# A change to a kernel

A Trainium2 kernel in Tile. Each change is traced through the code before it is run; then its result is given, and at the end why.

## The inputs

From the reference program:

~~~python
D_MODEL = 2048
BATCH = 1
SEQ = 256
DEPTH = 1
MLA_HEADS = 16
MLA_Q_RANK = 512
MLA_KV_RANK = 256
MLA_NOPE_DIM = 128
MLA_ROPE_DIM = 64
MLA_V_DIM = 128
ROPE_THETA = 10000.0
SWA_Q_HEADS = 32
SWA_KV_HEADS = 4
SWA_HEAD_DIM = 64
SWA_GROUP = SWA_Q_HEADS // SWA_KV_HEADS
WINDOW = 128
BLOCK = 128
REL_BUCKETS = 32
REL_MAX_DIST = 128
D_FF = 5632
CONV_WIDTH = 3
N_BRANCHES = 2
EPS = 1e-6
MLA_WIDTH = MLA_HEADS * MLA_V_DIM
SWA_WIDTH = SWA_Q_HEADS * SWA_HEAD_DIM
SWA_KV_WIDTH = SWA_KV_HEADS * SWA_HEAD_DIM
IN_SPLITS = (MLA_Q_RANK, MLA_KV_RANK, MLA_ROPE_DIM, SWA_WIDTH, SWA_KV_WIDTH, SWA_KV_WIDTH, N_BRANCHES * D_MODEL)
IN_COLS = MLA_Q_RANK + MLA_KV_RANK + MLA_ROPE_DIM + SWA_WIDTH + 2 * SWA_KV_WIDTH + N_BRANCHES * D_MODEL
HEAD_DIM = 128
GRID_W = 64
Q_BLOCK = 128
A_Q_HEADS = 8
A_KV_HEADS = 2
A_GROUP = A_Q_HEADS // A_KV_HEADS
B_HEADS = 8
WIN_ROWS_MAX = 8
WIN_COLS = 16
A_WIDTH = A_Q_HEADS * HEAD_DIM
B_WIDTH = B_HEADS * HEAD_DIM
D_FF_2 = 4 * D_MODEL
def setup_inputs(seed=0):
    out = dict(first_inputs(seed))
    for name, value in second_inputs(seed + 1).items():
        if name != "x":
            out[name + "_2"] = value
    return out
def setup_inputs(seed=0):
    import zlib
    import numpy as np
    out = dict(_drawn_inputs(seed))
    spreads = {}
    factors = {'ffn_conv_b': 8.0,
     'q_norm_2': 8.0,
     'k_norm_2': 8.0,
     'pre_ple_norm_2': 7.006,
     'post_ple_norm_2': 2.73,
     'rel_pos_bias_2': 6.293}
    for name, (base, spread) in spreads.items():
        noise = np.random.default_rng([zlib.crc32(name.encode()), seed]).standard_normal(out[name].shape)
        drawn = base * np.exp(spread * noise) if base else spread * noise
        out[name] = __import__('jax').numpy.asarray(drawn.astype(out[name].dtype))
    for name, factor in factors.items():
        out[name] = (out[name] * factor).astype(out[name].dtype)
    return out
~~~

## The kernel

This version passes the check below. Parts that the changes do not touch are left out, as marked.

~~~python
import math
from contextlib import ExitStack
import numpy as np
import concourse.bass as bass
import concourse.tile as tile
from concourse import mybir
from concourse._compat import with_exitstack
F32 = mybir.dt.float32
F32R = mybir.dt.float32r
I32 = mybir.dt.int32
AF = mybir.ActivationFunctionType
ALU = mybir.AluOpType
AX = mybir.AxisListType
P = 128
T = 256
D = 2048
NEG = -1.0e30
POOL = True
WARM = 0
EPS = 1e-6
GRID_W = 64
def _wst(w):
    k, n = w.shape
    kt, nt = k // P, n // P
    a = w.reshape(kt, P, nt, P).transpose(2, 1, 0, 3)
    if kt >= 8:
        return a.reshape(nt, P, kt // 8, 8 * P).transpose(0, 2, 1, 3).reshape(-1, P, 8 * P)
    g = 8 // kt
    return a.reshape(nt // g, g, P, kt * P).transpose(0, 2, 1, 3).reshape(-1, P, 8 * P)
def _act(w, nw, kp):
    k, n = w.shape
    a = w.reshape(k // P // kp, kp, P, n // nw, nw).transpose(3, 0, 2, 1, 4)
    return a.reshape(-1, P, kp * nw)
_SWA_PERM = [h for i in range(8) for h in (i, 8 + i)] + [h for i in range(8) for h in (16 + i, 24 + i)]
def _layout(inp):
# ... lines 36 to 63 left out
    up = f["ffn_w_up"][0].reshape(D, 2, 44, P).transpose(0, 2, 1, 3).reshape(D, 2 * 5632)
# ... lines 65 to 93 left out
    o["c_t5m"] = np.tile(np.where(valid, 0.0, NEG).astype(np.float32), (32, 1))
# ... lines 95 to 102 left out
    C = np.concatenate([np.cos(row), np.cos(row), np.cos(col), np.cos(col)], 1)
    S = np.concatenate([-np.sin(row), np.sin(row), -np.sin(col), np.sin(col)], 1)
# ... lines 105 to 109 left out
    o["c_win"] = np.tile(win, (1, 4))
    return {k: np.ascontiguousarray(v) for k, v in o.items()}
@with_exitstack
def two_blocks(ctx: ExitStack, tc: tile.TileContext, a, out):
    nc = tc.nc
    big = ctx.enter_context(tc.tile_pool(name="big", bufs=1))
    wp = ctx.enter_context(tc.tile_pool(name="wp", bufs=3))
    cst = ctx.enter_context(tc.tile_pool(name="cst", bufs=1))
    wk = ctx.enter_context(tc.tile_pool(name="wk", bufs=2))
    sm = ctx.enter_context(tc.tile_pool(name="sm", bufs=5))
    pmm = ctx.enter_context(tc.tile_pool(name="pmm", bufs=4, space=bass.MemoryType.PSUM))
    paux = ctx.enter_context(tc.tile_pool(name="paux", bufs=4, space=bass.MemoryType.PSUM))
    dr = ctx.enter_context(tc.tile_pool(name="dr", bufs=1, space=bass.MemoryType.DRAM))
    def tT(name, dt=F32R):
        return big.tile([P, 2, 16, T], dt, tag="T", name=name, bufs=3)
    def tA(name, shape=(P, 2, D)):
        return big.tile(list(shape), F32, tag="A", name=name, bufs=2)
    def tQ(name, shape=(P, D), dt=F32):
        return big.tile(list(shape), dt, tag="Q", name=name, bufs=2)
    def tS(name, shape, dt=F32):
        return big.tile(list(shape), dt, tag="S", name=name, bufs=2)
    def mm_ps(name):
        return pmm.tile([P, 512], F32, tag="mm", name=name)
    def aux_ps(name):
        return paux.tile([P, 512], F32, tag="aux", name=name)
    def small(n, name):
        return sm.tile([P, n], F32, tag=f"sm{n}", name=name)
    ident = cst.tile([P, P], F32, tag="ident", name="ident")
    nc.gpsimd.dma_start(out=ident, in_=a["c_ident"])
    def piece(ap, n, pool=False):
        st = wp.tile([P, n], F32, tag="wst", name="wst")
        nc.sync.dma_start(out=st, in_=ap)
        hi = wp.tile([P, n], F32R, tag="whi", name="whi")
        lo = wp.tile([P, n], F32R, tag="wlo", name="wlo")
        nc.scalar.copy(hi, st)
        (nc.gpsimd if pool else nc.vector).tensor_tensor(out=lo, in0=st, in1=hi.bitcast(F32), op=ALU.subtract)
        return hi, lo
    def wst_first(name, kt, xT, evac):
        xh, xl = xT
        ps = [mm_ps(f"ps_{name}_f{i}") for i in range(4)]
        for g in range(kt // 2):
            hi, lo = piece(a[name + "_f"][g], 8 * P, POOL)
            for j in range(2):
                k = 2 * g + j
                for i in range(4):
                    o = (j * 4 + i) * P
                    wh, wl = hi[:, o:o + P], lo[:, o:o + P]
                    nc.tensor.matmul(ps[i][:, :T], lhsT=wh, rhs=xh[:, k], start=k == 0, stop=False)
                    nc.tensor.matmul(ps[i][:, :T], lhsT=wl, rhs=xh[:, k], start=False, stop=False)
                    nc.tensor.matmul(ps[i][:, :T], lhsT=wh, rhs=xl[:, k], start=False, stop=k == kt - 1)
        for i in range(4):
            evac(i, ps[i][:, :T])
    def wst_tiles(name, tiles, kt, xT, evac, base=0):
        xh, xl = xT
        if kt >= 8:
            for i in tiles:
                ps = mm_ps(f"ps_{name}{i}")
                for h in range(kt // 8):
                    hi, lo = piece(a[name][(i - base) * (kt // 8) + h], 8 * P)
                    for k in range(8):
                        kk = h * 8 + k
                        wh, wl = hi[:, k * P:(k + 1) * P], lo[:, k * P:(k + 1) * P]
                        nc.tensor.matmul(ps[:, :T], lhsT=wh, rhs=xh[:, kk], start=kk == 0, stop=False)
                        nc.tensor.matmul(ps[:, :T], lhsT=wh, rhs=xl[:, kk], start=False, stop=False)
                        nc.tensor.matmul(ps[:, :T], lhsT=wl, rhs=xh[:, kk], start=False, stop=kk == kt - 1)
                evac(i, ps[:, :T])
                yield
        else:
            g = 8 // kt
            for pc in range(len(tiles) // g):
                hi, lo = piece(a[name][pc], 8 * P)
                for j in range(g):
                    i = pc * g + j
                    ps = mm_ps(f"ps_{name}{i}")
                    for k in range(kt):
                        o = (j * kt + k) * P
                        wh, wl = hi[:, o:o + P], lo[:, o:o + P]
                        nc.tensor.matmul(ps[:, :T], lhsT=wh, rhs=xh[:, k], start=k == 0, stop=False)
                        nc.tensor.matmul(ps[:, :T], lhsT=wh, rhs=xl[:, k], start=False, stop=False)
                        nc.tensor.matmul(ps[:, :T], lhsT=wl, rhs=xh[:, k], start=False, stop=k == kt - 1)
                    evac(i, ps[:, :T])
                    yield
    def act_panels(name, panels, nw, kp, kt, k0, k1, xT, evac, koff=0):
        xh, xl = xT
        for pn in panels:
            ps = [mm_ps(f"ps_{name}{pn}_{t}") for t in range(2)]
            for g in range(k0 // kp, k1 // kp):
                hi, lo = piece(a[name][pn * (kt // kp) + g], kp * nw)
                jt = [(j, t) for j in range(kp) for t in range(2)]
                if (g + 1) * kp == k1:
                    jt.sort(key=lambda v: v[1])
                for j, t in jt:
                    k = g * kp + j
                    wh, wl = hi[:, j * nw:(j + 1) * nw], lo[:, j * nw:(j + 1) * nw]
                    if True:
                        sh, sl = xh[:, k - koff, t * P:(t + 1) * P], xl[:, k - koff, t * P:(t + 1) * P]
                        nc.tensor.matmul(ps[t][:, :nw], lhsT=sh, rhs=wh, start=k == k0, stop=False)
                        nc.tensor.matmul(ps[t][:, :nw], lhsT=sh, rhs=wl, start=False, stop=False)
                        nc.tensor.matmul(ps[t][:, :nw], lhsT=sl, rhs=wh, start=False, stop=k == k1 - 1)
            for t in range(2):
                evac(pn, t, ps[t][:, :nw])
            yield
    def act_first(panels, kt, xT):
        xh, xl = xT
        ps = [[mm_ps(f"ps_{name}{pn}_{t}") for t in range(2)] for name, pn, _, _ in panels]
        for g in range(kt // 2):
            for (name, pn, nw, _), pst in zip(panels, ps):
                hi, lo = piece(a[name][pn * (kt // 2) + g], 2 * nw, POOL)
                for j in range(2):
                    k = 2 * g + j
                    wh, wl = hi[:, j * nw:(j + 1) * nw], lo[:, j * nw:(j + 1) * nw]
                    for t in range(2):
                        sh, sl = xh[:, k, t * P:(t + 1) * P], xl[:, k, t * P:(t + 1) * P]
                        nc.tensor.matmul(pst[t][:, :nw], lhsT=sh, rhs=wh, start=k == 0, stop=False)
                        nc.tensor.matmul(pst[t][:, :nw], lhsT=sh, rhs=wl, start=False, stop=False)
                        nc.tensor.matmul(pst[t][:, :nw], lhsT=sl, rhs=wh, start=False, stop=k == kt - 1)
        for (_, pn, nw, evac), pst in zip(panels, ps):
            for t in range(2):
                evac(pn, t, pst[t][:, :nw])
    def run(gen):
        for _ in gen:
            pass
    def weave(main, filler, per):
        fl = iter(filler)
        acc = 0.0
        for _ in main:
            acc += per
            while acc >= 1:
                next(fl, None)
                acc -= 1
        for _ in fl:
            pass
    def rsqrt(ss, n, cols, out=None):
        v = small(cols, "v")
        y = small(cols, "y") if out is None else out
        t = small(cols, "t")
        u = small(cols, "u")
        nc.vector.tensor_scalar(out=v, in0=ss, scalar1=1.0 / n, scalar2=EPS, op0=ALU.mult, op1=ALU.add)
        nc.vector.tensor_scalar(out=y.bitcast(I32), in0=v.bitcast(I32), scalar1=-0.5, scalar2=1597463007.0,
                                op0=ALU.mult, op1=ALU.add)
        nc.vector.tensor_scalar(out=u, in0=v, scalar1=-0.5, scalar2=None, op0=ALU.mult)
        for it in range(3):
            if cols <= 2:
                for c in range(cols):
                    s = slice(c, c + 1)
                    nc.vector.scalar_tensor_tensor(out=t[:, s], in0=y[:, s], scalar=y[:, s], in1=u[:, s],
                                                   op0=ALU.mult, op1=ALU.mult)
            else:
                nc.vector.tensor_tensor(out=t, in0=y, in1=y, op=ALU.mult)
                nc.vector.tensor_tensor(out=t, in0=t, in1=u, op=ALU.mult)
            nc.vector.scalar_tensor_tensor(out=y, in0=t, scalar=1.5, in1=y, op0=ALU.add, op1=ALU.mult)
        return y
    def gain(name, n=D):
        g = tQ(f"g_{name}", (P, n))
        nc.gpsimd.dma_start(out=g, in_=a[name].partition_broadcast(P))
        return g
    def split_to(hi, lo, src):
        nc.scalar.copy(hi, src)
        nc.vector.tensor_tensor(out=lo, in0=src, in1=hi.bitcast(F32), op=ALU.subtract)
    def transpose_split(src, n, hiT, loT, t):
        for g in range(0, n, 4):
            m = min(4, n - g)
            tp = aux_ps("tp")
            for j in range(m):
                nc.tensor.transpose(tp[:, j * P:(j + 1) * P], src[:, (g + j) * P:(g + j + 1) * P], ident)
            v = tp[:, :m * P].rearrange("p (j q) -> p j q", j=m)
            split_to(hiT[:, g:g + m, t * P:(t + 1) * P], loT[:, g:g + m, t * P:(t + 1) * P], v)
    def scaled_split(hT, k, src, g):
        nc.scalar.activation(hT[:, 0, k], src, AF.Copy, scale=g)
        nc.vector.scalar_tensor_tensor(out=hT[:, 1, k], in0=src, scalar=g, in1=hT[:, 0, k].bitcast(F32),
                                       op0=ALU.mult, op1=ALU.subtract)
    def row_stats(x, bc=True):
        ss = cst.tile([P, 2, 4], F32, tag="ss", name="ssx", bufs=2)
        for t in range(2):
            for c in range(4):
                junk = wk.tile([P, 512], F32, tag="p", name="junk", bufs=3)
                nc.scalar.activation(junk, x[:, t, c * 512:(c + 1) * 512], AF.Square, accum_out=ss[:, t, c:c + 1])
        s2 = small(2, "s2")
        nc.vector.tensor_reduce(out=s2, in_=ss, axis=AX.X, op=ALU.add)
        r = cst.tile([P, 2], F32, tag="r", name="r", bufs=2)
        rsqrt(s2, D, 2, out=r)
        if not bc:
            return r, None
        rp = aux_ps("rp")
        for t in range(2):
            nc.tensor.matmul(rp[:, t * P:(t + 1) * P], lhsT=r[:, t:t + 1].to_broadcast([P, P]), rhs=ident,
                             start=True, stop=True)
        R = tQ("R", (P, T))
        nc.vector.tensor_copy(R, rp[:, :T])
        return r, R
    def residual(x, y, ss, gi=None, hT=None):
        if WARM:
            warm()
        s2 = small(2, "s2")
        nc.vector.tensor_reduce(out=s2, in_=ss, axis=AX.X, op=ALU.add)
        r = small(2, "r2")
        rsqrt(s2, D, 2, out=r)
        for c in range(8):
            sl = slice(c * 256, (c + 1) * 256)
            for t in range(2):
                nc.vector.scalar_tensor_tensor(out=x[:, t, sl], in0=y[:, t, sl], scalar=r[:, t:t + 1],
                                               in1=x[:, t, sl], op0=ALU.mult, op1=ALU.add)
            if hT is not None:
                tp = aux_ps("tp")
                for k in range(2):
                    for t in range(2):
                        nc.tensor.transpose(tp[:, k * T + t * P:k * T + (t + 1) * P],
                                            x[:, t, (2 * c + k) * P:(2 * c + k + 1) * P], ident)
                for k in range(2):
                    kt = 2 * c + k
                    scaled_split(hT, kt, tp[:, k * T:(k + 1) * T], gpre[:, gi, kt:kt + 1])
    def warm():
        ps = aux_ps("warm")
        for i in range(WARM):
            nc.tensor.matmul(ps, lhsT=ident, rhs=wz, start=True, stop=True)
    def stats(tag):
        return cst.tile([P, 2, 4], F32, tag="ss", name=f"ss{tag}", bufs=2)
    gpre = cst.tile([P, 5, 16], F32, tag="gpre", name="gpre")
    nc.scalar.dma_start(out=gpre, in_=a["g_pre"])
    xT = tA("xT", (P, 16, T))
    x = tA("x")
    hT = tT("hT")
    hp = (hT[:, 0], hT[:, 1])
    for c in range(8):
        nc.scalar.dma_start(out=xT[:, 2 * c:2 * c + 2], in_=a["xT"][:, 2 * c:2 * c + 2])
        for k in (2 * c, 2 * c + 1):
            scaled_split(hT, k, xT[:, k], gpre[:, 0, k:k + 1])
    for t in range(2):
        nc.gpsimd.dma_start(out=x[:, t], in_=a["x"][t * P:(t + 1) * P, :])
    r1, R1 = row_stats(x)
    causal = cst.tile([P, T], F32, tag="mask", name="causal")
    nc.gpsimd.dma_start(out=causal, in_=a["c_causal"])
    rk = cst.tile([P, 2, T], F32, tag="tab", name="rk")
    rope = rk[:, 0].rearrange("p (t c d) -> p t c d", t=2, c=2)
    krT = rk[:, 1]
    nc.gpsimd.dma_start(out=rope, in_=a["c_rope"])
    relt = wk.tile([32, 32], F32, tag="p", name="relt", bufs=3)
    nc.gpsimd.dma_start(out=relt, in_=a["rel_table"])
    t5 = wk.tile([32, 384], F32, tag="p", name="t5", bufs=3)
    nc.gpsimd.dma_start(out=t5, in_=a["c_t5"])
    t5m = wk.tile([32, 384], F32, tag="pT", name="t5m")
# ... lines 351 to 353 left out
    bsb = wk.tile([32, 384], F32, tag="bias", name="bsb")
    nc.vector.tensor_tensor(out=bsb, in0=bps[:32, :384], in1=t5m, op=ALU.add)
    bdr = dr.tile([32, 384], F32, name="bdr")
    nc.gpsimd.dma_start(out=bdr, in_=bsb)
    sink = cst.tile([P, 32], F32, tag="sink", name="sink")
    nc.gpsimd.dma_start(out=sink, in_=a["swa_sinks"].partition_broadcast(P))
    nsink = cst.tile([P, 32], F32, tag="nsink", name="nsink")
# ... lines 361 to 363 left out
    def latent_norm(ps, n, gt, dst, t):
        junk = wk.tile([P, 512], F32, tag="p", name="junk", bufs=3)
        ss = small(1, "s1")
        nc.scalar.activation(junk[:, :n], ps, AF.Square, scale=r1[:, t:t + 1], accum_out=ss)
        r = rsqrt(ss, n, 1)
        nc.vector.tensor_tensor(out=r, in0=r, in1=r1[:, t:t + 1], op=ALU.mult)
        cn = wk.tile([P, 512], F32, tag="pT", name="cn")
        nc.vector.scalar_tensor_tensor(out=cn[:, :n], in0=ps, scalar=r, in1=gt, op0=ALU.mult, op1=ALU.mult)
        transpose_split(cn, n // P, dst[:, 0], dst[:, 1], t)
    gq = wk.tile([P, 512], F32, tag="bias", name="gq")
    nc.gpsimd.dma_start(out=gq, in_=a["mla_q_norm"].partition_broadcast(P))
    gkv = wk.tile([P, 256], F32, tag="bias", name="gkv")
    nc.gpsimd.dma_start(out=gkv, in_=a["mla_kv_norm"].partition_broadcast(P))
    def ev_cq(pn, t, ps):
        latent_norm(ps, 512, gq, cqT, t)
    def ev_ckv(pn, t, ps):
        latent_norm(ps[:, :256], 256, gkv, ckvT, t)
        kr = wk.tile([P, 64], F32, tag="bias", name="kr")
        nc.scalar.activation(kr, ps[:, 256:320], AF.Copy, scale=r1[:, t:t + 1])
        t1 = wk.tile([P, 2, 64], F32, tag="p", name="kr1", bufs=3)
        t2 = wk.tile([P, 2, 64], F32, tag="pT", name="kr2")
# ... lines 385 to 389 left out
        tp = aux_ps("krtp")
# ... lines 391 to 393 left out
    def rev(v):
        return v.rearrange("p (b q) -> p b q", b=2)[:, :, ::-1]
    def fwd(v):
        return v.rearrange("p (b q) -> p b q", b=2)
    qs = tA("qs", (P, 16, T))
    kvs = tS("kvs", (P, 2, 2, T))
    def ev_ks(i, ps):
        nc.vector.tensor_tensor(out=kvs[:, 0, i], in0=ps, in1=R1, op=ALU.mult)
    def ev_vs(pn, t, ps):
        nc.scalar.activation(kvs[:, 1, t], ps, AF.Copy, scale=r1[:, t:t + 1])
    def ev_qs(i, ps):
        nc.vector.scalar_tensor_tensor(out=rev(qs[:, i]), in0=fwd(ps), scalar=0.125, in1=fwd(R1),
                                       op0=ALU.mult, op1=ALU.mult)
# ... lines 407 to 410 left out
    def ev_gate(i, ps):
        nc.vector.tensor_tensor(out=gT[:, i], in0=ps, in1=R1, op=ALU.mult)
    def swa():
        st = {}
        def scores(i):
            bt = wk.tile([P, 2, T], F32, tag="bias", name="bt")
# ... lines 417 to 424 left out
            for e in range(2):
# ... lines 426 to 431 left out
                p = wk.tile([P, 512], F32, tag="p", name="p", bufs=3)
# ... lines 433 to 455 left out
        def pv(i):
            pp = st.pop(i)
            po_ = aux_ps("pv")
            for e in range(2):
# ... lines 460 to 462 left out
                pT = wk.tile([P, 512], F32, tag="pT", name="pT")
# ... lines 464 to 491 left out
    def ev_qn(i, ps):
        nc.scalar.copy(qn[:, i], ps)
    def ev_kn(i, ps):
        nc.vector.tensor_copy(kn[:, i], ps)
    def ev_va(pn, t, ps):
        nc.scalar.copy(va[:, t, pn * 512:(pn + 1) * 512], ps)
    def ev_qr(pn, t, ps):
        t1 = wk.tile([P, 8, 64], F32, tag="p", name="qr1", bufs=3)
        t2 = wk.tile([P, 8, 64], F32, tag="pT", name="qr2")
# ... lines 501 to 503 left out
        s1 = rope[:, t, 1, 32:].unsqueeze(1).to_broadcast([P, 8, 32])
# ... lines 505 to 509 left out
        tp = aux_ps("qrtp")
# ... lines 511 to 520 left out
    def mla():
        st = {}
        def scores(h):
# ... lines 524 to 530 left out
            p = wk.tile([P, 512], F32, tag="p", name="p", bufs=3)
# ... lines 532 to 543 left out
        def pv(h):
            p = st.pop(h)
            tp = aux_ps("ptp")
            for j in range(3):
                nc.tensor.transpose(tp[:, j * P:(j + 1) * P], p[:, j * P:(j + 1) * P], ident)
            pT = wk.tile([P, 512], F32, tag="pT", name="pT")
            nc.scalar.copy(pT[:, :384], tp[:, :384])
            po = aux_ps("pv")
            nc.tensor.matmul(po[:, 0:256], lhsT=va[:, 0, h * P:(h + 1) * P], rhs=pT[:, 0:256], start=True, stop=False)
            nc.tensor.matmul(po[:, 128:256], lhsT=va[:, 1, h * P:(h + 1) * P], rhs=pT[:, 256:384],
                             start=False, stop=True)
            nc.vector.tensor_copy(qn[:, h], po[:, :T])
# ... lines 556 to 561 left out
    def ev_swa(i, ps):
        nc.vector.tensor_tensor(out=gT[:, 16 + i], in0=ps, in1=gT[:, 16 + i], op=ALU.mult)
# ... lines 564 to 567 left out
    mT = tT("mT")
    def ev_mla(i, ps):
        m = wk.tile([P, T], F32, tag="p", name="m", bufs=3)
        nc.vector.tensor_tensor(out=m, in0=ps, in1=gT[:, i], op=ALU.mult)
        nc.gpsimd.tensor_tensor(out=m, in0=m, in1=gT[:, 16 + i], op=ALU.add)
        split_to(mT[:, 0, i], mT[:, 1, i], m)
# ... lines 574 to 578 left out
    ss = stats("a")
    def make_ev(y, ss, g, acc, last):
        def ev(pn, t, ps):
            sl = slice(pn * 512, (pn + 1) * 512)
            if not last:
                if acc:
                    nc.vector.tensor_tensor(out=y[:, t, sl], in0=ps, in1=y[:, t, sl], op=ALU.add)
                else:
                    nc.scalar.copy(y[:, t, sl], ps)
                return
            junk = wk.tile([P, 512], F32, tag="p", name="junk", bufs=3)
            if acc:
                nc.vector.tensor_tensor(out=y[:, t, sl], in0=ps, in1=y[:, t, sl], op=ALU.add)
                nc.scalar.activation(junk, y[:, t, sl], AF.Square, accum_out=ss[:, t, pn:pn + 1])
                nc.gpsimd.tensor_tensor(out=y[:, t, sl], in0=y[:, t, sl], in1=g[:, sl], op=ALU.mult)
            else:
                nc.scalar.activation(junk, ps, AF.Square, accum_out=ss[:, t, pn:pn + 1])
                nc.vector.tensor_tensor(out=y[:, t, sl], in0=ps, in1=g[:, sl], op=ALU.mult)
        return ev
    g = gain("norm_mix_post")
    run(act_panels("w_out", range(4), 512, 2, 16, 0, 16, (mT[:, 0], mT[:, 1]), make_ev(y, ss, g, False, True)))
    hT = tT("hT2")
    residual(x, y, ss, 1, hT)
    r2, R2 = row_stats(x)
    hp = (hT[:, 0], hT[:, 1])
    cw = cst.tile([P, 3, 44], F32, tag="cw", name="cw")
    nc.gpsimd.dma_start(out=cw, in_=a["conv_w"])
    cb = cst.tile([P, 44], F32, tag="cb", name="cb")
    nc.gpsimd.dma_start(out=cb, in_=a["conv_b"])
    y = tA("yf")
    ss = stats("b")
    g = gain("norm_ffn_post")
    def ffn_up(blk, gt, base):
        hold = {}
        def ev(i, ps):
            j = i // 2
            if i % 2 == 0:
                av = wk.tile([P, T], F32, tag="pT", name="av")
                nc.vector.tensor_tensor(out=av, in0=ps, in1=R2, op=ALU.mult)
                c = wk.tile([P, T], F32, tag="p", name="c", bufs=3)
                nc.scalar.activation(c, av, AF.Identity, bias=cb[:, j:j + 1], scale=cw[:, 2, j:j + 1])
                nc.vector.scalar_tensor_tensor(out=c[:, 1:], in0=av[:, :T - 1], scalar=cw[:, 1, j:j + 1],
                                               in1=c[:, 1:], op0=ALU.mult, op1=ALU.add)
                nc.vector.scalar_tensor_tensor(out=c[:, 2:], in0=av[:, :T - 2], scalar=cw[:, 0, j:j + 1],
                                               in1=c[:, 2:], op0=ALU.mult, op1=ALU.add)
                nc.scalar.activation(c, c, AF.Gelu_apprx_tanh)
                nc.gpsimd.tensor_tensor(out=c, in0=c, in1=R2, op=ALU.mult)
                hold[j] = c
            else:
                c = hold.pop(j)
                nc.vector.tensor_tensor(out=c, in0=ps, in1=c, op=ALU.mult)
                split_to(gt[:, 0, j - base], gt[:, 1, j - base], c)
        lo = 2 * blk[0]
        if lo == 0:
            wst_first("w_up", 16, hp, ev)
            lo = 4
        run(wst_tiles("w_up", range(lo, 2 * blk[1]), 16, hp, ev, base=4))
    def down(name, kt, blk, gt, first, last):
        run(act_panels(name, range(4), 512, 2, kt, blk[0], blk[1], (gt[:, 0], gt[:, 1]),
                       make_ev(y, ss, g, not first, last), koff=blk[0]))
    def blocked_ffn(blocks, up, dn_name, kt):
        gts = {}
        for b, blk in enumerate(blocks):
            gts[b] = tT("gb")
            up(blk, gts[b], blk[0])
            if b >= 1:
                down(dn_name, kt, blocks[b - 1], gts.pop(b - 1), b == 1, False)
        b = len(blocks) - 1
        down(dn_name, kt, blocks[b], gts.pop(b), False, True)
    blocked_ffn([(0, 16), (16, 32), (32, 44)], ffn_up, "w_down", 44)
    hT = tT("hT3")
    residual(x, y, ss, 2, hT)
    r3, R3 = row_stats(x)
    hp = (hT[:, 0], hT[:, 1])
    win = cst.tile([P, T], F32, tag="mask", name="win")
    nc.gpsimd.dma_start(out=win, in_=a["c_win"])
    axial = cst.tile([P, 2, 2, P], F32, tag="tab", name="axial")
    nc.gpsimd.dma_start(out=axial, in_=a["c_axial"])
    gqk = tS("gqk", (P, 2, P))
    nc.gpsimd.dma_start(out=gqk[:, 0], in_=a["q_norm_2"].partition_broadcast(P))
# ... lines 659 to 662 left out
    qb, kb, qka, vaa = big3[:, 0:8], big3[:, 8:16], big3[:, 16:26], big3[:, 26:28]
    vb = tQ("vb", (P, 2, 1024))
    ssq = cst.tile([P, 2, 10], F32, tag="ssq", name="ssq")
    def ev_qkva(pn, t, ps):
# ... lines 667 to 671 left out
        junk = wk.tile([P, 512], F32, tag="p", name="junk", bufs=3)
# ... lines 673 to 680 left out
    def rope_a(t):
# ... lines 682 to 686 left out
        for h0, nh in ((0, 4), (4, 4), (8, 2)):
            v = rv[:, h0:h0 + nh]
            t1 = wk.tile([P, 4, P], F32, tag="p", name="ra1", bufs=3)
            t2 = wk.tile([P, 4, P], F32, tag="pT", name="ra2")
# ... lines 691 to 699 left out
            for j in range(nh):
                nc.tensor.transpose(tp[:, j * P:(j + 1) * P], t1[:, j], ident)
            nc.scalar.copy(qka[:, h0:h0 + nh, t * P:(t + 1) * P],
                           tp[:, :nh * P].rearrange("p (j q) -> p j q", j=nh))
    act_first([("w_qkva", 0, 512, ev_qkva), ("w_qkva", 1, 512, ev_qkva)], 16, hp)
    run(act_panels("w_qkva", [2], 512, 2, 16, 0, 16, hp, ev_qkva))
    def ev_qkb(i, ps):
        if i < 8:
            nc.vector.scalar_tensor_tensor(out=rev(qb[:, i]), in0=fwd(ps), scalar=hsc, in1=fwd(R3),
                                           op0=ALU.mult, op1=ALU.mult)
        else:
            nc.vector.tensor_tensor(out=kb[:, i - 8], in0=ps, in1=R3, op=ALU.mult)
    def ev_vb(pn, t, ps):
        nc.scalar.activation(vb[:, t, pn * 512:(pn + 1) * 512], ps, AF.Copy, scale=r3[:, t:t + 1])
    oT = tT("oT")
    def attend(h, q, k, v, bias, dst):
# ... lines 716 to 718 left out
        p = wk.tile([P, 2, T], F32, tag="p", name="p", bufs=3)
# ... lines 720 to 737 left out
        tp = aux_ps("ptp")
        for kt in range(2):
            for b in range(2):
                nc.tensor.transpose(tp[:, (kt * 2 + b) * P:(kt * 2 + b + 1) * P], p[:, b, kt * P:(kt + 1) * P], ident)
        pT = wk.tile([P, 2, T], F32, tag="pT", name="pT")
        nc.scalar.copy(pT.rearrange("p a q -> p (a q)"), tp)
        po = aux_ps("pv")
        for kt in range(2):
# ... lines 746 to 751 left out
    def pipeline(gens):
        prev = None
        for gn in gens:
            next(gn)
            if prev is not None:
                next(prev)
            prev = gn
            yield
        next(prev)
        yield
    def att_a():
        return pipeline(attend(h, qka[:, h], qka[:, 8 + h // 4], lambda t, h=h: vaa[:, t, (h // 4) * P:(h // 4 + 1) * P],
                               None, h) for h in range(8))
    def win_bias(h):
        bt = wk.tile([P, 2, T], F32, tag="bias", name="wb")
        W = 127
        for b in range(2):
            for r in range(2):
                src = bass.AP(tensor=a["rpb"].tensor, offset=h * 15 * W + (6 - 2 * b + r) * W,
                              ap=[[1, 64], [W, 4], [1, 64]])
                nc.gpsimd.dma_start(out=bt[r * 64:(r + 1) * 64, b].rearrange("p (a c) -> p a c", a=4), in_=src)
            nc.gpsimd.tensor_tensor(out=bt[:, b], in0=bt[:, b], in1=win, op=ALU.add)
        return bt
    def att_b():
        return pipeline(attend(h, qb[:, h], kb[:, h], lambda t, h=h: vb[:, t, h * P:(h + 1) * P],
                               win_bias(h), 8 + h) for h in range(8))
# ... lines 778 to 780 left out
    ss = stats("c")
    op = (oT[:, 0], oT[:, 1])
    weave(att_b(), act_panels("w_o_2", range(4), 512, 2, 16, 0, 8, op, make_ev(y, ss, None, False, False)), 0.5)
    g = gain("post_mix_norm_2")
    run(act_panels("w_o_2", range(4), 512, 2, 16, 8, 16, op, make_ev(y, ss, g, True, True)))
    hT = tT("hT4")
    residual(x, y, ss, 3, hT)
    r4, R4 = row_stats(x)
    hp = (hT[:, 0], hT[:, 1])
    y = tA("yp")
    ss = stats("d")
    g = gain("post_mlp_norm_2")
    def mlp_up(blk, gt, base):
        def ev(i, ps):
            r = wk.tile([P, T], F32, tag="p", name="r", bufs=3)
            nc.vector.scalar_tensor_tensor(out=r, in0=ps, scalar=0.0, in1=R4, op0=ALU.max, op1=ALU.mult)
            nc.vector.tensor_tensor(out=r, in0=r, in1=r, op=ALU.mult)
            split_to(gt[:, 0, i - base], gt[:, 1, i - base], r)
        lo = blk[0]
        if lo == 0:
            wst_first("w_up_2", 16, hp, ev)
            lo = 4
        run(wst_tiles("w_up_2", range(lo, blk[1]), 16, hp, ev, base=4))
    blocked_ffn([(0, 16), (16, 32), (32, 48), (48, 64)], mlp_up, "w_down_2", 64)
    e = tT("e", F32).rearrange("p a b q -> p (a b q)")[:, :2 * D].rearrange("p (t d) -> p t d", t=2)
    pst = tS("pst", (P, 2, T))
    nc.gpsimd.dma_start(out=pst, in_=a["pT"])
    psp = tS("psp", (P, 2, 2, T), F32R)
    split_to(psp[:, 0], psp[:, 1], pst)
    def ev_pp(pn, t, ps):
        nc.vector.tensor_copy(e[:, t, pn * 512:(pn + 1) * 512], ps)
    run(act_panels("w_pp", range(4), 512, 2, 2, 0, 2, (psp[:, 0], psp[:, 1]), ev_pp))
    hT = tT("hT5")
    residual(x, y, ss, 4, hT)
    r5, _ = row_stats(x, False)
    hp = (hT[:, 0], hT[:, 1])
    ss = stats("e")
    g = gain("post_ple_norm_2")
    def ev_pg(pn, t, ps):
        sl = slice(pn * 512, (pn + 1) * 512)
        s = wk.tile([P, 512], F32, tag="p", name="s", bufs=3)
        nc.scalar.activation(s, ps, AF.Sigmoid, scale=r5[:, t:t + 1])
        nc.vector.tensor_tensor(out=e[:, t, sl], in0=e[:, t, sl], in1=s, op=ALU.mult)
        nc.scalar.activation(s, e[:, t, sl], AF.Square, accum_out=ss[:, t, pn:pn + 1])
        nc.gpsimd.tensor_tensor(out=e[:, t, sl], in0=e[:, t, sl], in1=g[:, sl], op=ALU.mult)
    act_first([("w_pg", 0, 512, ev_pg), ("w_pg", 1, 512, ev_pg)], 16, hp)
    run(act_panels("w_pg", range(2, 4), 512, 2, 16, 0, 16, hp, ev_pg))
    residual(x, e, ss)
    for t in range(2):
        nc.sync.dma_start(out=out[t * P:(t + 1) * P, :], in_=x[:, t])
def kernel(**inputs):
    import concourse.bacc as _bacc
    from concourse.bass_utils import run_bass_kernel_spmd as _run
    data = _layout(inputs)
    nc = _bacc.Bacc("TRN2", target_bir_lowering=False, num_devices=1)
    arrays, aps = {}, {}
    for name, v in data.items():
        arrays[f"in_{name}_dram"] = v
        aps[name] = nc.dram_tensor(f"in_{name}_dram", v.shape, mybir.dt.from_np(v.dtype), kind="ExternalInput").ap()
    out = nc.dram_tensor("out_0_dram", (T, D), F32, kind="ExternalOutput").ap()
    with tile.TileContext(nc, schedule_with_timeline_sim=True) as tc:
        two_blocks(tc, aps, out)
    r = _run(nc, [arrays], core_ids=[0])
    return r.results[0]["out_0_dram"].reshape(1, T, D)
~~~

## The check

Each version is built for the chip and then run in the instruction-level simulator with its race detector on. The run must end, and the outputs must be finite and agree with the reference within bounds. A version can fail by a data race, a semaphore race, a deadlock, NaN or inf, wrong values, a read of memory that it has not written, or a refusal by the build. The simulator fills memory that was never written with NaN and refuses most reads of bytes that still belong to an earlier tile. Tile gives a tile its slot at its first write; tiles of one tag take their slots in the order in which the code first writes them, while other ready work may be reordered; a deadlock over slots is found when the kernel is built.

## Change 1, to the kernel above

~~~diff
--- before.py
+++ after.py
@@ -15,8 +15,6 @@
 T = 256
 D = 2048
 NEG = -1.0e30
-POOL = True
-WARM = 0
 EPS = 1e-6
 GRID_W = 64
 def _wst(w):
@@ -136,29 +134,98 @@
         return sm.tile([P, n], F32, tag=f"sm{n}", name=name)
     ident = cst.tile([P, P], F32, tag="ident", name="ident")
     nc.gpsimd.dma_start(out=ident, in_=a["c_ident"])
-    def piece(ap, n, pool=False):
+    def piece(ap, n, pool=False, into=None):
         st = wp.tile([P, n], F32, tag="wst", name="wst")
         nc.sync.dma_start(out=st, in_=ap)
-        hi = wp.tile([P, n], F32R, tag="whi", name="whi")
-        lo = wp.tile([P, n], F32R, tag="wlo", name="wlo")
+        if into is None:
+            hi = wp.tile([P, n], F32R, tag="whi", name="whi")
+            lo = wp.tile([P, n], F32R, tag="wlo", name="wlo")
+        else:
+            hi, lo = into[:, 0, :n], into[:, 1, :n]
         nc.scalar.copy(hi, st)
         (nc.gpsimd if pool else nc.vector).tensor_tensor(out=lo, in0=st, in1=hi.bitcast(F32), op=ALU.subtract)
         return hi, lo
+    def hold():
+        t = tT("hold").rearrange("p a b q -> p (a b q)").rearrange("p (g s n) -> p g s n", g=4, s=2)
+        return [t[:, g] for g in range(4)]
+    def after(later, earlier):
+        tc.add_manual_dep(later.ins, earlier.ins.name,
+                          mybir.DependencyInfo(mybir.DependencyClass.NoSync, mybir.DependencyReason.DATA),
+                          reason="issue order")
     def wst_first(name, kt, xT, evac):
         xh, xl = xT
         ps = [mm_ps(f"ps_{name}_f{i}") for i in range(4)]
-        for g in range(kt // 2):
-            hi, lo = piece(a[name + "_f"][g], 8 * P, POOL)
+        for i in range(4):
+            nc.tensor.matmul(ps[i][:, :T], lhsT=zero[:, :P], rhs=zero, start=True, stop=False)
+        w = {}
+        end = []
+        def load(g, into=None):
+            w[g] = piece(a[name + "_f"][g], 8 * P, True, into)
+        def mm(g, t):
+            hi, lo = w[g]
+            sl = slice(t * P, (t + 1) * P)
             for j in range(2):
                 k = 2 * g + j
                 for i in range(4):
                     o = (j * 4 + i) * P
                     wh, wl = hi[:, o:o + P], lo[:, o:o + P]
-                    nc.tensor.matmul(ps[i][:, :T], lhsT=wh, rhs=xh[:, k], start=k == 0, stop=False)
-                    nc.tensor.matmul(ps[i][:, :T], lhsT=wl, rhs=xh[:, k], start=False, stop=False)
-                    nc.tensor.matmul(ps[i][:, :T], lhsT=wh, rhs=xl[:, k], start=False, stop=k == kt - 1)
-        for i in range(4):
-            evac(i, ps[i][:, :T])
+                    nc.tensor.matmul(ps[i][:, sl], lhsT=wh, rhs=xh[:, k, sl], start=False, stop=False)
+                    nc.tensor.matmul(ps[i][:, sl], lhsT=wl, rhs=xh[:, k, sl], start=False, stop=False)
+                    m = nc.tensor.matmul(ps[i][:, sl], lhsT=wh, rhs=xl[:, k, sl], start=False,
+                                         stop=k == kt - 1 and t == 1)
+                    if k == kt - 1:
+                        if t == 0:
+                            end.append(m)
+                        else:
+                            after(m, end[i])
+        def done():
+            for i in range(4):
+                evac(i, ps[i][:, :T])
+        return load, mm, done
+    def act_head(name, pn, nw, kt, xT, evac):
+        xh, xl = xT
+        ps = [mm_ps(f"ps_{name}{pn}_{t}") for t in range(2)]
+        w = {}
+        def load(g, into=None):
+            w[g] = piece(a[name][pn * (kt // 2) + g], 2 * nw, True, into)
+        def mm(g, t):
+            hi, lo = w[g]
+            sl = slice(t * P, (t + 1) * P)
+            for j in range(2):
+                k = 2 * g + j
+                wh, wl = hi[:, j * nw:(j + 1) * nw], lo[:, j * nw:(j + 1) * nw]
+                sh, sx = xh[:, k, sl], xl[:, k, sl]
+                nc.tensor.matmul(ps[t][:, :nw], lhsT=sh, rhs=wh, start=k == 0, stop=False)
+                nc.tensor.matmul(ps[t][:, :nw], lhsT=sh, rhs=wl, start=False, stop=False)
+                nc.tensor.matmul(ps[t][:, :nw], lhsT=sx, rhs=wh, start=False, stop=k == kt - 1)
+        def done():
+            for t in range(2):
+                evac(pn, t, ps[t][:, :nw])
+        return load, mm, done
+    def act_tail(name, pn, nw, kp, kt, k0, k1, xT, koff, room, lag=3):
+        xh, xl = xT
+        ps = [mm_ps(f"ps_{name}{pn}_{t}") for t in range(2)]
+        w = {}
+        gs = list(range(k0 // kp, k1 // kp))
+        seq = [(g, t) for g in gs[:-lag] for t in range(2)] + [(g, 0) for g in gs[-lag:]] + [None] + \
+            [(g, 1) for g in gs[-lag:]]
+        for q in seq:
+            if q is None:
+                yield 0, ps[0][:, :nw]
+                continue
+            g, t = q
+            if t == 0:
+                i = g - gs[-lag]
+                w[g] = piece(a[name][pn * (kt // kp) + g], kp * nw, False, room[i] if i >= 0 else None)
+            hi, lo = w[g]
+            for j in range(kp):
+                k = g * kp + j
+                wh, wl = hi[:, j * nw:(j + 1) * nw], lo[:, j * nw:(j + 1) * nw]
+                sh, sl = xh[:, k - koff, t * P:(t + 1) * P], xl[:, k - koff, t * P:(t + 1) * P]
+                nc.tensor.matmul(ps[t][:, :nw], lhsT=sh, rhs=wh, start=k == k0, stop=False)
+                nc.tensor.matmul(ps[t][:, :nw], lhsT=sh, rhs=wl, start=False, stop=False)
+                nc.tensor.matmul(ps[t][:, :nw], lhsT=sl, rhs=wh, start=False, stop=k == k1 - 1)
+        yield 1, ps[1][:, :nw]
     def wst_tiles(name, tiles, kt, xT, evac, base=0):
         xh, xl = xT
         if kt >= 8:
@@ -214,7 +281,7 @@
         ps = [[mm_ps(f"ps_{name}{pn}_{t}") for t in range(2)] for name, pn, _, _ in panels]
         for g in range(kt // 2):
             for (name, pn, nw, _), pst in zip(panels, ps):
-                hi, lo = piece(a[name][pn * (kt // 2) + g], 2 * nw, POOL)
+                hi, lo = piece(a[name][pn * (kt // 2) + g], 2 * nw, True)
                 for j in range(2):
                     k = 2 * g + j
                     wh, wl = hi[:, j * nw:(j + 1) * nw], lo[:, j * nw:(j + 1) * nw]
@@ -278,12 +345,11 @@
         nc.scalar.activation(hT[:, 0, k], src, AF.Copy, scale=g)
         nc.vector.scalar_tensor_tensor(out=hT[:, 1, k], in0=src, scalar=g, in1=hT[:, 0, k].bitcast(F32),
                                        op0=ALU.mult, op1=ALU.subtract)
-    def row_stats(x, bc=True):
-        ss = cst.tile([P, 2, 4], F32, tag="ss", name="ssx", bufs=2)
-        for t in range(2):
-            for c in range(4):
-                junk = wk.tile([P, 512], F32, tag="p", name="junk", bufs=3)
-                nc.scalar.activation(junk, x[:, t, c * 512:(c + 1) * 512], AF.Square, accum_out=ss[:, t, c:c + 1])
+    def row_squares(x, ss, t):
+        for c in range(4):
+            junk = wk.tile([P, 512], F32, tag="p", name="junk", bufs=3)
+            nc.scalar.activation(junk, x[:, t, c * 512:(c + 1) * 512], AF.Square, accum_out=ss[:, t, c:c + 1])
+    def row_stats(ss, bc=True):
         s2 = small(2, "s2")
         nc.vector.tensor_reduce(out=s2, in_=ss, axis=AX.X, op=ALU.add)
         r = cst.tile([P, 2], F32, tag="r", name="r", bufs=2)
@@ -298,32 +364,100 @@
         nc.vector.tensor_copy(R, rp[:, :T])
         return r, R
     def residual(x, y, ss, gi=None, hT=None):
-        if WARM:
-            warm()
-        s2 = small(2, "s2")
-        nc.vector.tensor_reduce(out=s2, in_=ss, axis=AX.X, op=ALU.add)
-        r = small(2, "r2")
-        rsqrt(s2, D, 2, out=r)
-        for c in range(8):
+        r = {}
+        def norm(t):
+            s1 = small(1, "s1")
+            nc.vector.tensor_reduce(out=s1, in_=ss[:, t], axis=AX.X, op=ALU.add)
+            r[t] = cst.tile([P, 1], F32, tag="rt", name="rt", bufs=4)
+            rsqrt(s1, D, 1, out=r[t])
+        def update(t, c):
             sl = slice(c * 256, (c + 1) * 256)
-            for t in range(2):
-                nc.vector.scalar_tensor_tensor(out=x[:, t, sl], in0=y[:, t, sl], scalar=r[:, t:t + 1],
-                                               in1=x[:, t, sl], op0=ALU.mult, op1=ALU.add)
+            nc.vector.scalar_tensor_tensor(out=x[:, t, sl], in0=y[:, t, sl], scalar=r[t], in1=x[:, t, sl],
+                                           op0=ALU.mult, op1=ALU.add)
             if hT is not None:
                 tp = aux_ps("tp")
                 for k in range(2):
-                    for t in range(2):
-                        nc.tensor.transpose(tp[:, k * T + t * P:k * T + (t + 1) * P],
-                                            x[:, t, (2 * c + k) * P:(2 * c + k + 1) * P], ident)
+                    nc.tensor.transpose(tp[:, k * P:(k + 1) * P], x[:, t, (2 * c + k) * P:(2 * c + k + 1) * P], ident)
                 for k in range(2):
                     kt = 2 * c + k
-                    scaled_split(hT, kt, tp[:, k * T:(k + 1) * T], gpre[:, gi, kt:kt + 1])
-    def warm():
-        ps = aux_ps("warm")
-        for i in range(WARM):
-            nc.tensor.matmul(ps, lhsT=ident, rhs=wz, start=True, stop=True)
+                    scaled_split(hT[:, :, :, t * P:(t + 1) * P], kt, tp[:, k * P:(k + 1) * P],
+                                 gpre[:, gi, kt:kt + 1])
+        return norm, update
+    edr = dr.tile([4, 2, P, 512], F32, name="edr")
+    def embed(pn, room):
+        pst = tS("pst", (P, 2, T))
+        nc.gpsimd.dma_start(out=pst, in_=a["pT"])
+        psp = tS("psp", (P, 2, 2, T), F32R)
+        split_to(psp[:, 0], psp[:, 1], pst)
+        hi, lo = piece(a["w_pp"][pn], 1024, True, room)
+        ps = [mm_ps(f"ps_pp{pn}_{t}") for t in range(2)]
+        def mm():
+            for t in range(2):
+                for k in range(2):
+                    wh, wl = hi[:, k * 512:(k + 1) * 512], lo[:, k * 512:(k + 1) * 512]
+                    sh, sl = psp[:, 0, k, t * P:(t + 1) * P], psp[:, 1, k, t * P:(t + 1) * P]
+                    nc.tensor.matmul(ps[t], lhsT=sh, rhs=wh, start=k == 0, stop=False)
+                    nc.tensor.matmul(ps[t], lhsT=sh, rhs=wl, start=False, stop=False)
+                    nc.tensor.matmul(ps[t], lhsT=sl, rhs=wh, start=False, stop=k == 1)
+        def done():
+            for t in range(2):
+                e = wk.tile([P, 512], F32, tag="pT", name="pe")
+                nc.scalar.copy(e, ps[t])
+                nc.gpsimd.dma_start(out=edr[pn, t], in_=e)
+        return mm, done
+    def boundary(tail, ev, pn_e, res, head, x, bc=True):
+        norm, update = res
+        name, pn, nw, kp, kt, k0, k1, xT, koff = tail
+        room = hold()
+        it = act_tail(name, pn, nw, kp, kt, k0, k1, xT, koff, room)
+        t, ps = next(it)
+        emm, edone = embed(pn_e, room[3])
+        ev(pn, t, ps)
+        norm(0)
+        for c in range(4):
+            update(0, c)
+        t, ps = next(it)
+        load, mm, done = head()
+        for g in range(3):
+            load(g)
+        emm()
+        ev(pn, t, ps)
+        norm(1)
+        edone()
+        room = hold()
+        ss = cst.tile([P, 2, 4], F32, tag="ss", name="ssx", bufs=2)
+        mm(0, 0)
+        update(0, 4)
+        update(1, 0)
+        mm(1, 0)
+        update(0, 5)
+        update(1, 1)
+        load(3, room[0])
+        mm(2, 0)
+        mm(0, 1)
+        for g in range(3, 8):
+            if g < 5:
+                update(0, g + 3)
+            update(1, g - 1)
+            if g == 7:
+                update(1, 7)
+            if g < 7:
+                load(g + 1, room[g - 2] if g < 6 else None)
+            mm(g, 0)
+            mm(g - 2, 1)
+            if g == 5:
+                row_squares(x, ss, 0)
+        mm(6, 1)
+        mm(7, 1)
+        row_squares(x, ss, 1)
+        r, R = row_stats(ss, bc)
+        return r, R, done
     def stats(tag):
         return cst.tile([P, 2, 4], F32, tag="ss", name=f"ss{tag}", bufs=2)
+    zf = cst.tile([1, T], F32, tag="zf", name="zf")
+    nc.vector.memset(zf, 0.0)
+    zero = cst.tile([1, T], F32R, tag="zero", name="zero")
+    nc.vector.tensor_copy(zero, zf)
     gpre = cst.tile([P, 5, 16], F32, tag="gpre", name="gpre")
     nc.scalar.dma_start(out=gpre, in_=a["g_pre"])
     xT = tA("xT", (P, 16, T))
@@ -336,7 +470,10 @@
             scaled_split(hT, k, xT[:, k], gpre[:, 0, k:k + 1])
     for t in range(2):
         nc.gpsimd.dma_start(out=x[:, t], in_=a["x"][t * P:(t + 1) * P, :])
-    r1, R1 = row_stats(x)
+    ss1 = stats("x")
+    for t in range(2):
+        row_squares(x, ss1, t)
+    r1, R1 = row_stats(ss1)
     causal = cst.tile([P, T], F32, tag="mask", name="causal")
     nc.gpsimd.dma_start(out=causal, in_=a["c_causal"])
     rk = cst.tile([P, 2, T], F32, tag="tab", name="rk")
@@ -596,11 +733,14 @@
                 nc.vector.tensor_tensor(out=y[:, t, sl], in0=ps, in1=g[:, sl], op=ALU.mult)
         return ev
     g = gain("norm_mix_post")
-    run(act_panels("w_out", range(4), 512, 2, 16, 0, 16, (mT[:, 0], mT[:, 1]), make_ev(y, ss, g, False, True)))
+    ev = make_ev(y, ss, g, False, True)
+    mp = (mT[:, 0], mT[:, 1])
+    run(act_panels("w_out", range(3), 512, 2, 16, 0, 16, mp, ev))
     hT = tT("hT2")
-    residual(x, y, ss, 1, hT)
-    r2, R2 = row_stats(x)
     hp = (hT[:, 0], hT[:, 1])
+    up_ev = {}
+    r2, R2, up_done = boundary(("w_out", 3, 512, 2, 16, 0, 16, mp, 0), ev, 0, residual(x, y, ss, 1, hT),
+                               lambda: wst_first("w_up", 16, hp, lambda i, ps: up_ev[0](i, ps)), x)
     cw = cst.tile([P, 3, 44], F32, tag="cw", name="cw")
     nc.gpsimd.dma_start(out=cw, in_=a["conv_w"])
     cb = cst.tile([P, 44], F32, tag="cb", name="cb")
@@ -630,26 +770,30 @@
                 split_to(gt[:, 0, j - base], gt[:, 1, j - base], c)
         lo = 2 * blk[0]
         if lo == 0:
-            wst_first("w_up", 16, hp, ev)
+            up_ev[0] = ev
+            up_done()
             lo = 4
         run(wst_tiles("w_up", range(lo, 2 * blk[1]), 16, hp, ev, base=4))
-    def down(name, kt, blk, gt, first, last):
-        run(act_panels(name, range(4), 512, 2, kt, blk[0], blk[1], (gt[:, 0], gt[:, 1]),
-                       make_ev(y, ss, g, not first, last), koff=blk[0]))
-    def blocked_ffn(blocks, up, dn_name, kt):
+    def down(name, kt, blk, gt, y, ss, g, first, last):
+        ev = make_ev(y, ss, g, not first, last)
+        gp = (gt[:, 0], gt[:, 1])
+        run(act_panels(name, range(3 if last else 4), 512, 2, kt, blk[0], blk[1], gp, ev, koff=blk[0]))
+        return (name, 3, 512, 2, kt, blk[0], blk[1], gp, blk[0]), ev
+    def blocked_ffn(blocks, up, dn_name, kt, y, ss, g):
         gts = {}
         for b, blk in enumerate(blocks):
             gts[b] = tT("gb")
             up(blk, gts[b], blk[0])
             if b >= 1:
-                down(dn_name, kt, blocks[b - 1], gts.pop(b - 1), b == 1, False)
+                down(dn_name, kt, blocks[b - 1], gts.pop(b - 1), y, ss, g, b == 1, False)
         b = len(blocks) - 1
-        down(dn_name, kt, blocks[b], gts.pop(b), False, True)
-    blocked_ffn([(0, 16), (16, 32), (32, 44)], ffn_up, "w_down", 44)
+        return down(dn_name, kt, blocks[b], gts.pop(b), y, ss, g, False, True)
+    tail, ev = blocked_ffn([(0, 16), (16, 32), (32, 44)], ffn_up, "w_down", 44, y, ss, g)
     hT = tT("hT3")
-    residual(x, y, ss, 2, hT)
-    r3, R3 = row_stats(x)
     hp = (hT[:, 0], hT[:, 1])
+    qkva_ev = {}
+    r3, R3, qkva_done = boundary(tail, ev, 1, residual(x, y, ss, 2, hT),
+                                 lambda: act_head("w_qkva", 0, 512, 16, hp, lambda *v: qkva_ev[0](*v)), x)
     win = cst.tile([P, T], F32, tag="mask", name="win")
     nc.gpsimd.dma_start(out=win, in_=a["c_win"])
     axial = cst.tile([P, 2, 2, P], F32, tag="tab", name="axial")
@@ -701,8 +845,9 @@
                 nc.tensor.transpose(tp[:, j * P:(j + 1) * P], t1[:, j], ident)
             nc.scalar.copy(qka[:, h0:h0 + nh, t * P:(t + 1) * P],
                            tp[:, :nh * P].rearrange("p (j q) -> p j q", j=nh))
-    act_first([("w_qkva", 0, 512, ev_qkva), ("w_qkva", 1, 512, ev_qkva)], 16, hp)
-    run(act_panels("w_qkva", [2], 512, 2, 16, 0, 16, hp, ev_qkva))
+    qkva_ev[0] = ev_qkva
+    qkva_done()
+    run(act_panels("w_qkva", [1, 2], 512, 2, 16, 0, 16, hp, ev_qkva))
     def ev_qkb(i, ps):
         if i < 8:
             nc.vector.scalar_tensor_tensor(out=rev(qb[:, i]), in0=fwd(ps), scalar=hsc, in1=fwd(R3),
@@ -782,11 +927,13 @@
     op = (oT[:, 0], oT[:, 1])
     weave(att_b(), act_panels("w_o_2", range(4), 512, 2, 16, 0, 8, op, make_ev(y, ss, None, False, False)), 0.5)
     g = gain("post_mix_norm_2")
-    run(act_panels("w_o_2", range(4), 512, 2, 16, 8, 16, op, make_ev(y, ss, g, True, True)))
+    ev = make_ev(y, ss, g, True, True)
+    run(act_panels("w_o_2", range(3), 512, 2, 16, 8, 16, op, ev))
     hT = tT("hT4")
-    residual(x, y, ss, 3, hT)
-    r4, R4 = row_stats(x)
     hp = (hT[:, 0], hT[:, 1])
+    up_ev = {}
+    r4, R4, up_done = boundary(("w_o_2", 3, 512, 2, 16, 8, 16, op, 0), ev, 2, residual(x, y, ss, 3, hT),
+                               lambda: wst_first("w_up_2", 16, hp, lambda i, ps: up_ev[0](i, ps)), x)
     y = tA("yp")
     ss = stats("d")
     g = gain("post_mlp_norm_2")
@@ -798,22 +945,20 @@
             split_to(gt[:, 0, i - base], gt[:, 1, i - base], r)
         lo = blk[0]
         if lo == 0:
-            wst_first("w_up_2", 16, hp, ev)
+            up_ev[0] = ev
+            up_done()
             lo = 4
         run(wst_tiles("w_up_2", range(lo, blk[1]), 16, hp, ev, base=4))
-    blocked_ffn([(0, 16), (16, 32), (32, 48), (48, 64)], mlp_up, "w_down_2", 64)
+    tail, ev = blocked_ffn([(0, 16), (16, 32), (32, 48), (48, 64)], mlp_up, "w_down_2", 64, y, ss, g)
+    hT = tT("hT5")
+    hp = (hT[:, 0], hT[:, 1])
+    pg_ev = {}
+    r5, _, pg_done = boundary(tail, ev, 3, residual(x, y, ss, 4, hT),
+                              lambda: act_head("w_pg", 0, 512, 16, hp, lambda *v: pg_ev[0](*v)), x, False)
     e = tT("e", F32).rearrange("p a b q -> p (a b q)")[:, :2 * D].rearrange("p (t d) -> p t d", t=2)
-    pst = tS("pst", (P, 2, T))
-    nc.gpsimd.dma_start(out=pst, in_=a["pT"])
-    psp = tS("psp", (P, 2, 2, T), F32R)
-    split_to(psp[:, 0], psp[:, 1], pst)
-    def ev_pp(pn, t, ps):
-        nc.vector.tensor_copy(e[:, t, pn * 512:(pn + 1) * 512], ps)
-    run(act_panels("w_pp", range(4), 512, 2, 2, 0, 2, (psp[:, 0], psp[:, 1]), ev_pp))
-    hT = tT("hT5")
-    residual(x, y, ss, 4, hT)
-    r5, _ = row_stats(x, False)
-    hp = (hT[:, 0], hT[:, 1])
+    for pn in range(4):
+        for t in range(2):
+            nc.gpsimd.dma_start(out=e[:, t, pn * 512:(pn + 1) * 512], in_=edr[pn, t])
     ss = stats("e")
     g = gain("post_ple_norm_2")
     def ev_pg(pn, t, ps):
@@ -823,11 +968,18 @@
         nc.vector.tensor_tensor(out=e[:, t, sl], in0=e[:, t, sl], in1=s, op=ALU.mult)
         nc.scalar.activation(s, e[:, t, sl], AF.Square, accum_out=ss[:, t, pn:pn + 1])
         nc.gpsimd.tensor_tensor(out=e[:, t, sl], in0=e[:, t, sl], in1=g[:, sl], op=ALU.mult)
-    act_first([("w_pg", 0, 512, ev_pg), ("w_pg", 1, 512, ev_pg)], 16, hp)
-    run(act_panels("w_pg", range(2, 4), 512, 2, 16, 0, 16, hp, ev_pg))
-    residual(x, e, ss)
-    for t in range(2):
-        nc.sync.dma_start(out=out[t * P:(t + 1) * P, :], in_=x[:, t])
+    pg_ev[0] = ev_pg
+    pg_done()
+    run(act_panels("w_pg", [1, 2], 512, 2, 16, 0, 16, hp, ev_pg))
+    norm, update = residual(x, e, ss)
+    for t, ps in act_tail("w_pg", 3, 512, 2, 16, 0, 16, hp, 0, hold()):
+        ev_pg(3, t, ps)
+        norm(t)
+        for c in range(8):
+            update(t, c)
+            if c % 2:
+                sl = slice((c - 1) * 256, (c + 1) * 256)
+                nc.sync.dma_start(out=out[t * P:(t + 1) * P, sl], in_=x[:, t, sl])
 def kernel(**inputs):
     import concourse.bacc as _bacc
     from concourse.bass_utils import run_bass_kernel_spmd as _run
~~~

### Trace

1. Hunks in order.
 - Constants `POOL`, `WARM` go.
 - `piece` gains `into`: it writes hi/lo into a slice instead of tags `whi`/`wlo`.
 - `hold()` takes a tag `T` tile (3 slots) as four [P, 2, 1024] rooms. `after` adds a NoSync edge.
 - `wst_first` opens four `mm` banks with zero matmuls and returns `load, mm, done`. `act_head` and `act_tail` are new, with two `mm` banks each.
 - `act_first` passes `True`. `row_stats` is split into squares and stats. `residual` returns `norm, update` per row half; new tag `rt`, 4 slots.
 - `edr` is a DRAM tile. `embed` uses tag `S`, two `mm` banks, and tag `pT` tiles `pe`. `boundary` interleaves tail, embed, residual and head.
 - `zf`, `zero` are new constants. `row_stats` callers, `blocked_ffn`, `down`, the four boundaries, the load of `e` from `edr` and the chunked final store follow.

2. Shapes. `tT("hold")` is 2*16*256 = 8192 elements per partition, and "(g s n)" with g=4, s=2 gives n=1024. Every `into` piece has n = 8*P or 2*512 = 1024, so `into[:, 0, :n]` fits. hi is F32R in both paths, so `hi.bitcast(F32)` is unchanged. Closed.

3. Does the zero matmul give right sums? `lhsT=zero[:, :P], rhs=zero` has K=1, 128 output partitions, 256 columns, `start=True`. The Trainium skill's PSUM page says such a matmul clears the bank's bits, overwrites, and sets the bits of its columns. Later matmuls on `[:, sl]` have `start=False` and add to zero, so the two 128-column halves share the bank without a second clear. `zero` is written by `tensor_copy` before use. Closed.

4. Are all weights and chunks present before each `mm`? Loads: 0, 1, 2 in `whi`/`wlo` (3 slots), 3 into room[0], then at g=3, 4, 5 loads 4, 5, 6 into room[1..3], and at g=6 load 7 into `whi`. The last reuses piece 0's slot, whose last reader `mm(0, 1)` is issued before the loop. Row half 0 gets chunks 0-3, then 4, 5, then 6, 7 at g=3, 4. Row half 1 gets 0, 1, then 2..6 at g=3..7, then 7. `mm(7, 0)` needs chunk 7 of half 0, done at g=4; `mm(g - 2, 1)` at g=7 needs chunk 5, done at g=6; `mm(6, 1)` and `mm(7, 1)` follow `update(1, 7)`. Closed by those lines.

5. Tag `T` at boundary 1. `hT2` is named first, but its first write is `update(0, 0)`, after the tail has written the first room. With `mT`, first hold and `hT2` in three slots, the second hold, first written at `load(3, room[0])`, can take `mT`'s slot after the tail's matmuls. The first hold stays live until `emm`, since `embed` puts the `w_pp` piece in `room[3]`. Tag `T` alone holds no cycle here, but the first hold's release hangs on `emm`.

6. Tag `mm`, `bufs=4`, at boundary 1. First writes in code order:
 - `act_tail`: `ps[0]`, `ps[1]`, two slots.
 - `embed(pn_e, room[3])` only names its two tiles; its matmuls are inside `mm()`.
 - `load, mm, done = head()` runs `wst_first`, whose loop `nc.tensor.matmul(ps[i][:, :T], lhsT=zero[:, :P], rhs=zero, start=True, stop=False)` first-writes four tiles at once.
 - `emm()` first-writes embed's two tiles.
 Head tiles 0 and 1 take the slots of an earlier panel; 2 and 3 take the tail's slots once `ev(pn, 0, ps)` and `ev(pn, 1, ps)` have read them. The second `ev` stands later in the code, but needs only the tail's matmuls, so that is no cycle. From there the four head tiles occupy all four slots.

7. When do the head tiles release? Only `done()` reads them: `evac(i, ps[i][:, :T])`, called as `up_done()` inside `ffn_up`. So embed's tiles cannot get a slot before at least one evacuation from `up_done()` has run. Is that merely slow, or circular?

8. The evacuation for i = 0 in `ffn_up` is `av = wk.tile([P, T], F32, tag="pT", name="av")` followed by `tensor_tensor(out=av, in0=ps, in1=R2, ...)`. Tag `pT` has two slots (`wk`, `bufs=2`). What is first-written to `pT` before it? `edone()` in `boundary` does, for both t, `e = wk.tile([P, 512], F32, tag="pT", name="pe")` and `nc.scalar.copy(e, ps[t])`, and `boundary` issues `edone()` well before `up_done()`. Tiles of one tag are first written in code order, so `av` comes after both `pe` tiles.

9. The ring: `pe` is written from embed's `ps[t]`, which needs `emm`'s matmuls; these need an `mm` slot; every `mm` slot is a `wst_first` tile; tile 0 is released by the evacuation that writes `av`; `av` follows `pe`. Could another head tile free first? i=1 does `c = hold.pop(j)`, the tile made at i=0 from `av`. i=2 writes an `av` of its own in tag `pT`, and i=3 needs the i=2 result. All four wait. Could embed's tiles overtake the head's? Their first write comes later in tag `mm`, so no. The ring closes on every schedule.

10. Do the other boundaries repeat it? Boundaries 2 and 4 use `act_head`, whose two tiles are first written at `mm(0, 0)` and `mm(0, 1)`, after `emm()`, so embed gets its slots first and `edone` frees them. Boundary 3 uses `wst_first` again, so embed again waits behind four head tiles. There `mlp_up`'s `ev` writes tag `p`, not `pT`, and evacuates without waiting on `pe`; that ring does not form through `pT`. The deadlock is thus met first at boundary 1.

11. Remaining places, briefly. `rt`: two tiles per residual, four slots. Tag `sm1` in `rsqrt(s1, D, 1, out=r[t])`: s1, v, t, u, four of five slots. `edr` is filled for pn 0..3, one per boundary, before the read into `e`. `act_tail` for `w_o_2`: groups 4..7, the first normal and three into rooms 0..2, `koff` 0 with `op` indexed 8..15. The last call, 8 groups with `lag=3`, has the same form. The final store reads x columns after the `update` pair that completes them. `_layout`, `ev_ckv`, `ev_qkva`, `swa`, `mla` and `attend` are partly left out; the ring uses none of them.

12. Weighing: arithmetic, coverage and accumulation flags hold. One fault stands and does not depend on timing: at the first boundary the four `wst_first` banks, opened by zero matmuls before `emm()`, exhaust tag `mm`, and their only release needs `av` behind `pe` in tag `pT`. The forecast is a deadlock over slots, found when the kernel is built.

Verdict before the run: it deadlocks (chance of passing: 4 in 100).

### Result

The version was refused by the build.

~~~text
ValueError: Not enough space for pool "wk" with 14 kb per partition, max_allocated=0 in MemoryType.SB. There was 12.71875 kb per partition left
  Pool allocated at kernel.py:116
  line 994, in kernel: two_blocks(tc, aps, out)
~~~

## Trying a fix

The build asks 14 KiB per partition for `wk` and finds 12.71875 left, 1.28125 short. The 14 is unchanged: `p` 3 x 2, `pT` 2 x 2, `bias` 2 x 2. The change enlarged `cst`, allocated before it: `zf` and `zero`, though one partition high, reserve 1 KiB each on all partitions; four `rt` slots, padded to 32 bytes, add 0.125. Without these 2.125, 14.84375 remained, leaving 0.84375 for `sm`. A repair has to return all of that: the zeros become short-lived tiles in existing `p` slots, and the row scales go back to one `small(2, "r2")`. Step 9's ring would be met later, at scheduling; opening the banks inside `mm(0, 0)`, after `emm()`, breaks it at boundary 1 and keeps boundary 3 in the same safe order.

~~~diff
--- before.py
+++ after.py
@@ -156,6 +156,4 @@
         xh, xl = xT
         ps = [mm_ps(f"ps_{name}_f{i}") for i in range(4)]
-        for i in range(4):
-            nc.tensor.matmul(ps[i][:, :T], lhsT=zero[:, :P], rhs=zero, start=True, stop=False)
         w = {}
         end = []
@@ -163,4 +161,11 @@
             w[g] = piece(a[name + "_f"][g], 8 * P, True, into)
         def mm(g, t):
+            if g == 0 and t == 0:
+                zf = wk.tile([1, T], F32, tag="p", name="zf", bufs=3)
+                nc.vector.memset(zf, 0.0)
+                zero = wk.tile([1, T], F32R, tag="p", name="zero", bufs=3)
+                nc.vector.tensor_copy(zero, zf)
+                for i in range(4):
+                    nc.tensor.matmul(ps[i][:, :T], lhsT=zero[:, :P], rhs=zero, start=True, stop=False)
             hi, lo = w[g]
             sl = slice(t * P, (t + 1) * P)
@@ -365,13 +370,12 @@
         return r, R
     def residual(x, y, ss, gi=None, hT=None):
-        r = {}
+        r = small(2, "r2")
         def norm(t):
             s1 = small(1, "s1")
             nc.vector.tensor_reduce(out=s1, in_=ss[:, t], axis=AX.X, op=ALU.add)
-            r[t] = cst.tile([P, 1], F32, tag="rt", name="rt", bufs=4)
-            rsqrt(s1, D, 1, out=r[t])
+            rsqrt(s1, D, 1, out=r[:, t:t + 1])
         def update(t, c):
             sl = slice(c * 256, (c + 1) * 256)
-            nc.vector.scalar_tensor_tensor(out=x[:, t, sl], in0=y[:, t, sl], scalar=r[t], in1=x[:, t, sl],
+            nc.vector.scalar_tensor_tensor(out=x[:, t, sl], in0=y[:, t, sl], scalar=r[:, t:t + 1], in1=x[:, t, sl],
                                            op0=ALU.mult, op1=ALU.add)
             if hT is not None:
@@ -455,8 +459,4 @@
     def stats(tag):
         return cst.tile([P, 2, 4], F32, tag="ss", name=f"ss{tag}", bufs=2)
-    zf = cst.tile([1, T], F32, tag="zf", name="zf")
-    nc.vector.memset(zf, 0.0)
-    zero = cst.tile([1, T], F32R, tag="zero", name="zero")
-    nc.vector.tensor_copy(zero, zf)
     gpre = cst.tile([P, 5, 16], F32, tag="gpre", name="gpre")
     nc.scalar.dma_start(out=gpre, in_=a["g_pre"])
~~~

`cst` returns to its earlier size, so `wk` gets 14 of 14.84375 KiB and `sm` keeps its old room. At both `wst_first` boundaries embed's two `mm` tiles now come before the four head tiles, and `edone` frees them without `av`. `zf` and `zero` take two of three `p` slots until the banks open; `r2` takes one of five `sm2` slots. The main risk is a later fault in the long schedule, over slots or the NoSync edge, which the refusal hid. Chance of passing: 66 in 100.

The patched version passed the check.

The pass shows that the patched version fits and completes; it was not run on a chip. The patch cures the shortage and keeps the interleaving. It gives up the early opening of the banks and the separate `rt` slots. Step 9's ring was neither met nor refuted, and moving the zero matmuls was not tested alone. "keeps boundary 3 in the same safe order" is wrong in "keeps": the failing version wrote the head's tiles before embed's there too, and the patch reverses that order. "A repair has to return all of that" was not shown: returning `zf` and `zero` alone would leave 14.71875 KiB, which is 0.71875 after `wk`, and the full need of `sm` rests on left-out lines.

## Why change 1 failed

For each tag an SBUF pool here takes its largest tile's whole free-dimension size, padded to 32 bytes, times the tag's slots, on every partition, however few partitions a tile uses, and a pool opened later gets only what remains. Before the change no zero tiles existed and the row scales sat in `sm2` slots that the kernel already reserved, so `wk` fitted, with the remainder left for `sm`.

On a chip. The build refuses this version, so no program exists and nothing reaches a chip.

The trace in hindsight. Step 3 examined `zero` only for its values, and step 1 listed `zf`, `zero` and `rt` with no bytes. No step summed SBUF. So step 12's "One fault stands" was false, since the SBUF shortage stood as well, and the verdict of a deadlock named a failure that the build did not report.

The printed lines give 96 + 32 + 16 + 8 KiB for `big` (tags T, A, Q, S, taking S from `psp`), 36 for `wp`, 14 for `wk`. The printed `cst` tiles, padded to 32 bytes, make 5120 bytes before the change and 7296 after. That is 209.125 KiB before `sm`, against the roughly 208 KiB usable that the Trainium skill's SBUF page gives. If exactly 208 KiB is usable, the message's figure implies 160 bytes more, which the printed tiles do not identify.

Steps 6 to 9 forecast a ring of `mm` and `pT` slots. The build stopped at the shortage, and the patched version frees the space and moves the zero matmuls behind `emm()` at once, so neither result confirms or refutes the ring.

To carry over. When a change adds tiles to a kernel whose pools nearly fill SBUF, count for each new tag its largest tile's free-dimension bytes, in full even if it has one partition, times its slots, and total the pools against the usable size. A tile that shares an existing tag and is no larger than its slots adds no bytes.
